# A change to a kernel

A Trainium2 kernel in Tile for eight cores. Each change is traced through the code before it is run; then its result is given, and at the end why.

## The inputs

From the reference program:

~~~python
D_MODEL = 1024
BATCH = 1
SEQ = 128
DEPTH = 1
DEC_BATCH = 1
DEC_SEQ = 1024
PAST_LEN = 128
GRID_W = 64
POS_BASE = 10000.0
D_SSD = 1024
SSD_HEAD_DIM = 64
SSD_HEADS = D_SSD // SSD_HEAD_DIM
SSD_GROUPS = 2
SSD_HPG = SSD_HEADS // SSD_GROUPS
SSD_STATE = 128
SSD_CONV = 3
SSD_CHUNK = 128
SSD_CONV_DIM = D_SSD + 2 * SSD_GROUPS * SSD_STATE
D_SGU = 1024
SGU_GROUPS = 8
SGU_GROUP_DIM = D_SGU // SGU_GROUPS
SGU_CHUNK = 128
D_FF = 4 * D_MODEL
D_IN_PROJ = D_SSD + SSD_CONV_DIM + 2 * SSD_HEADS + 2 * D_SGU + 2 * D_MODEL
DN_ALPHA = (2.0 * DEPTH) ** 0.25
DN_BETA = (8.0 * DEPTH) ** -0.25
EPS = 1e-5
kernel_name = 'hybrid_ssd_sgu_diffusion_step'
~~~

The reference program's inputs, by name, type and shape, before any split over the cores:

~~~text
x_prompt: bfloat16 [1, 128, 1024]
x_sample: bfloat16 [1, 1024, 1024]
state_ssd_fwd: bfloat16 [1, 1, 16, 64, 128]
state_ssd_bwd: bfloat16 [1, 1, 16, 64, 128]
c: bfloat16 [1, 1024]
c_ctx: bfloat16 [1024]
w_ada: bfloat16 [1, 1024, 6144]
b_ada: bfloat16 [1, 6144]
w_in: bfloat16 [1, 1024, 6688]
conv_w: bfloat16 [1, 3, 1536]
conv_b: bfloat16 [1, 1536]
dt_bias_fwd: bfloat16 [1, 16]
dt_bias_bwd: bfloat16 [1, 16]
a_log_fwd: bfloat16 [1, 16]
a_log_bwd: bfloat16 [1, 16]
d_skip: bfloat16 [1, 16]
ssd_norm_w: bfloat16 [1, 1024]
sgu_ln_g: bfloat16 [1, 1024]
sgu_ln_b: bfloat16 [1, 1024]
w_spatial: bfloat16 [1, 8, 128, 128]
b_spatial: bfloat16 [1, 8, 128]
w_proj_a: bfloat16 [1, 1024, 1024]
w_proj_b: bfloat16 [1, 1024, 1024]
w_out: bfloat16 [1, 1024, 1024]
ln1_g: bfloat16 [1, 1024]
ln1_b: bfloat16 [1, 1024]
w_ff1: bfloat16 [1, 1024, 4096]
w_ff2: bfloat16 [1, 4096, 1024]
ln2_g: bfloat16 [1, 1024]
ln2_b: bfloat16 [1, 1024]
~~~

## The kernel

This version passes the check below.

~~~python
import numpy as np
import ml_dtypes
import concourse.bass as bass
from concourse import mybir
BF = mybir.dt.bfloat16
F32 = mybir.dt.float32
AF = mybir.ActivationFunctionType
ALU = mybir.AluOpType
AX = mybir.AxisListType
GRP = [list(range(8))]
ds = bass.ds
ALPHA = float(2.0 ** 0.25)
EPS = 1e-5
T = 1152
NT = 144
HT = 72
SO = 1
PO = 1027
TW = 1156
def input_shard_spec():
    return {}
def _consts():
    c = np.zeros((128, 3 * 128 + 36 + 512), np.float32)
    c[:, 0:128] = np.eye(128)
    j = np.arange(128)
    c[:, 128:256] = (j[:, None] <= j[None, :])
    c[:, 256:384] = (j[:, None] >= j[None, :])
    for q in range(108):
        c[q, 384 + q % 36] = -1.0
    m = np.where(c[:, 128:256] > 0, 0.0, -30000.0)
    c[:, 420:676] = np.concatenate([m, m], 1)
    c[:, 676:932] = np.concatenate([m.T, m.T], 1)
    q = 256
    omega = (1.0 / (10000.0 ** (np.arange(q, dtype=np.float32) / q))).astype(np.float32)
    r = np.arange(16, dtype=np.float32)[:, None] * omega
    col = np.arange(64, dtype=np.float32)[:, None] * omega
    p = np.zeros((80, 2048), np.float32)
    p[0:16, 0:512] = np.concatenate([np.sin(r), np.cos(r)], -1)
    p[16:80, 512:1024] = np.concatenate([np.sin(col), np.cos(col)], -1)
    t = np.arange(1024)
    p[t // 64, 1024 + t] = 1.0
    p[16 + t % 64, 1024 + t] = 1.0
    return c.astype(ml_dtypes.bfloat16), p.astype(ml_dtypes.bfloat16)
def kernel(tc, ins, outs):
    nc = tc.nc
    pe, act, dve, pool, sp = nc.tensor, nc.scalar, nc.vector, nc.gpsimd, nc.sync
    cst, post = _consts()
    cst_d = nc.inline_tensor(cst, name="cst_tab")
    pos_d = nc.inline_tensor(post, name="pos_tab")
    pid = nc.partition_id()
    from contextlib import ExitStack
    def mm(out, lhsT, rhs, start, stop, **kw):
        return pe.matmul(out, lhsT, rhs, start=start, stop=stop, **kw)
    def bc(ap, shape):
        return ap.to_broadcast(shape)
    win = ins["w_in"][0].rearrange("(k p) n -> p k n", p=128)
    wada = ins["w_ada"][0].rearrange("(k p) n -> p k n", p=128)
    SYNC = mybir.DependencyInfo(mybir.DependencyClass.Sync, mybir.DependencyReason.DATA)
    st = ExitStack()
    with st:
        P = st.enter_context(tc.tile_pool(name="P", bufs=1))
        PS = st.enter_context(tc.tile_pool(name="PS", bufs=8, space=bass.MemoryType.PSUM))
        W = st.enter_context(tc.tile_pool(name="W", bufs=4))
        X = st.enter_context(tc.tile_pool(name="X", bufs=1))
        cnt = [0]
        def sm(shape=(128, 512), dt=F32):
            cnt[0] += 1
            return PS.tile(list(shape), dt, name="sm%d" % cnt[0], tag="sm")
        def pt(name, shape, dt=BF, pool_=None, tag=None):
            return (pool_ or P).tile(list(shape), dt, name=name, tag=tag or name)
        mall1 = pt("mall1", [128, 8, 4], F32)
        mall2 = pt("mall2", [128, 8, 8], F32)
        strecv = pt("strecv", [128, 8, 18], F32)
        bcr = pt("bcr", [128, 8, 288])
        sa = pt("sa", [128, 8, 288])
        ra = pt("ra", [128, 8, 288])
        sb = pt("sb", [128, 8, 288])
        rb = pt("rb", [128, 8, 288])
        hsend = pt("hsend", [128, 256])
        hr = pt("hr", [128, 8, 256])
        cst_ = ExitStack()
        cc = cst_.enter_context(
            tc.collective(
                replica_groups=GRP,
                shared_outs=[mall1[:], mall2[:], strecv[:], bcr[:], ra[:], rb[:], hr[:]],
                sems=7,
            )
        )
        sems = list(cc.sems)
        def gather(i, out, in_, pat="R p f -> S p R f"):
            inc = cc.remote_dma_broadcast_einops(out, in_, remote_sem=sems[i], repeat=pat)
            cc.wait_inc(sems[i], inc, acquire=[out])
        def a2a(i, out, in_):
            inc = cc.remote_dma_broadcast_einops(out, in_, remote_sem=sems[i], rearrange="R p S f -> S p R f")
            cc.wait_inc(sems[i], inc, acquire=[out])
        A = tc.tile_pool(name="A", bufs=1)
        a = A.__enter__()
        queue = []
        def bulk(out, in_):
            d = sp.dma_start(out=out, in_=in_)
            if len(queue) >= 3:
                tc.add_manual_dep(d.ins, queue[-3].ins.name, SYNC, reason="few loads in flight")
            queue.append(d)
        man = ExitStack()
        ET = mybir.EngineType
        man.enter_context(tc.manual_schedule(engines={ET.PE, ET.Activation, ET.DVE, ET.Pool}))
        cs = pt("cs", [128, 932])
        crow = pt("crow", [16, 128])
        act.dma_start(out=cs[:, 0:420], in_=cst_d[:, 0:420])
        act.dma_start(out=crow[0:8, :], in_=ins["c_ctx"].rearrange("(k p) -> k p", p=128))
        act.dma_start(out=crow[8:16, :], in_=ins["c"][0].rearrange("(k p) -> k p", p=128))
        algf = pt("algf", [128, 32], BF)
        for i, n in enumerate(["fwd", "bwd"]):
            act.dma_start(out=algf[:, 16 * i : 16 * i + 16], in_=bc(ins["a_log_" + n][:, :], [128, 16]))
        ada = W.tile([128, 8, 1024], BF, name="ada", tag="w")
        bulk(ada[:, :, 0:256], wada[:, :, ds(pid * 256, 256)])
        pos = pt("pos", [80, 2048], BF, a, tag="Hb")
        bulk(pos[:], pos_d[:])
        bada = pt("bada", [1, 768], BF)
        pool.dma_start(out=bada[:, 0:256], in_=ins["b_ada"][:, ds(pid * 256, 256)])
        xraw = pt("xraw", [128, 9, 1024], BF, X, tag="S4")
        xsv = ins["x_sample"][0].rearrange("(c p) f -> p c f", p=128)
        bulk(xraw[:, 8, :], ins["x_prompt"][0])
        for i in range(4):
            bulk(xraw[:, 2 * i : 2 * i + 2, :], xsv[:, 2 * i : 2 * i + 2, :])
        wblk = {}
        offs = {"x": pid * 128 + 1024, "u": pid * 128 + 2592, "z": pid * 128, "ga": pid * 128 + 4640, "gb": pid * 128 + 5664}
        def ldblk(n):
            wblk[n] = pt("w_" + n, [128, 8, 128], BF, a)
            bulk(wblk[n][:], win[:, :, ds(offs[n], 128)])
        ldblk("x")
        wC = pt("wC", [128, 8, 256], BF, a, tag="xst")
        bulk(ada[:, :, 768:1024], win[:, :, 2048:2304])
        bulk(wC[:], win[:, :, 2304:2560])
        wv = pt("wv", [128, 8, 132], BF, a)
        bulk(wv[:, :, 0:128], win[:, :, ds(pid * 128 + 3616, 128)])
        bulk(wv[:, :, 128:130], win[:, :, ds(pid * 2 + 2560, 2)])
        bulk(wv[:, :, 130:132], win[:, :, ds(pid * 2 + 2576, 2)])
        ldblk("u")
        bulk(ada[:, :, 256:768], wada[:, :, ds(pid * 512 + 2048, 512)])
        ldblk("z")
        xown = pt("xown", [128, 1024], BF, a, tag="zs")
        bulk(xown[:], ins["x_sample"][0, ds(pid * 128, 128), :])
        xownp = pt("xownp", [16, 1024], BF, a, tag="G")
        bulk(xownp[:], ins["x_prompt"][0, ds(pid * 16, 16), :])
        pown = pt("pown", [80, 128], BF, a)
        bulk(pown[:], pos_d[:, ds(1024 + pid * 128, 128)])
        ldblk("ga")
        ldblk("gb")
        sp.dma_start(out=cs[:, 420:932], in_=cst_d[:, 420:932])
        h0 = pt("h0", [128, 2, 128], BF, a)
        for i, n in enumerate(["fwd", "bwd"]):
            sp.dma_start(out=h0[:, i, :], in_=ins["state_ssd_" + n][0, 0][ds(pid * 2, 2)].rearrange("h p n -> (h p) n"))
        wsp = pt("wsp", [128, 128], BF)
        sp.dma_start(out=wsp[:], in_=ins["w_spatial"][0, ds(pid, 1)].squeeze(0))
        bln = pt("bln", [128, 128], BF)
        sp.dma_start(out=bln[:], in_=bc(ins["sgu_ln_b"][:, ds(pid * 128, 128)], [128, 128]))
        bsp = pt("bsp", [1, 128], BF)
        sp.dma_start(out=bsp[:], in_=ins["b_spatial"][0, ds(pid, 1), :])
        R2 = pt("R2", [40, 128], BF)
        for i, n in enumerate(["ssd_norm_w", "ln1_g", "ln1_b", "ln2_g", "ln2_b"]):
            sp.dma_start(out=R2[8 * i : 8 * i + 8, :], in_=ins[n][0].rearrange("(k p) -> k p", p=128))
        l2 = pt("l2", [HT, 2, 1024], BF)
        for i, n in enumerate(["ln2_g", "ln2_b"]):
            sp.dma_start(out=l2[:, i, :], in_=bc(ins[n][:, :], [HT, 1024]))
        def wload(t, src):
            for i in range(4):
                bulk(t[:, 2 * i : 2 * i + 2, :], src[:, 2 * i : 2 * i + 2, :])
            return t
        wi = [0]
        def wslot(src):
            wi[0] += 1
            return wload(W.tile([128, 8, 1024], BF, name="wsl%d" % wi[0], tag="w"), src)
        kv = lambda ap: ap.rearrange("(k p) n -> p k n", p=128)
        f1v = kv(ins["w_ff1"][0])
        f2v = ins["w_ff2"][0].rearrange("(s k p) n -> s p k n", p=128, k=8)
        f1c = lambda i: f1v[:, :, 1024 * i : 1024 * i + 1024]
        w_pb = wslot(kv(ins["w_proj_b"][0]))
        w_pa = wslot(kv(ins["w_proj_a"][0]))
        w_o = wslot(kv(ins["w_out"][0]))
        w_f1 = [wslot(f1c(0))]
        w_f1.append(wload(X.tile([128, 8, 1024], BF, name="wf11", tag="S4"), f1c(1)))
        ident = cs[:, 0:128]
        U, L, S = cs[:, 128:256], cs[:, 256:384], cs[0:108, 384:420]
        U32 = pt("U32", [128, 128], F32)
        L32 = pt("L32", [128, 128], F32)
        O32 = pt("O32", [128, 128], F32)
        oD = pt("oD", [128, 128], BF)
        ones1 = pt("ones1", [1, 128], BF)
        warm = a.tile([128, 512], BF, name="warm", tag="yt", bufs=2)
        dve.memset(warm[:], 0.0)
        dve.memset(ones1[:], 1.0)
        dve.memset(O32[:], 1.0)
        dve.memset(oD[:], 1.0 / 1024)
        mhalf = pt("mhalf", [128, 9], F32)
        dve.memset(mhalf[:], -0.5)
        hT = pt("hT", [128, 8, TW], BF, X, tag="S5")
        pool.memset(hT[:, :, 0:1], 0.0)
        pool.memset(hT[:, :, 1025:1027], 0.0)
        pool.memset(hT[:, :, 1155:1156], 0.0)
        def warmup(n):
            ps = sm()
            for i in range(n):
                mm(ps[:], warm[:, 0:128], warm[:], True, True)
        warmup(6)
        psc = sm((128, 16))
        mm(psc[:], crow[:], ident[0:16, 0:16], True, True)
        sc = pt("sc", [128, 2, 8], BF)
        act.activation(out=sc[:].rearrange("p a k -> p (a k)"), in_=psc[:], func=AF.Silu)
        eaf = pt("eaf", [128, 32], F32)
        act.activation(out=eaf[:], in_=algf[:], func=AF.Exp)
        warmup(6)
        cols2 = []
        def modcols(i, c0, nb, all_):
            ps = sm((128, 16))
            for b in range(nb):
                o = c0 + 128 * b
                mm(ps[:, 2 * b : 2 * b + 2], bada[:, o : o + 128], ones1[:, 0:2], True, False)
                for k in range(8):
                    mm(ps[:, 2 * b : 2 * b + 2], ada[:, k, o : o + 128], sc[:, :, k], False, k == 7)
            col = pt("mcol%d" % i, [128, 2 * nb], F32)
            dve.tensor_copy(out=col[:], in_=ps[:, 0 : 2 * nb])
            if i == 0:
                gather(i, all_[:], col[:])
            else:
                cols2.append(col)
            return all_[:].rearrange("p r (b t) -> p (r b) t", t=2)
        mod1 = modcols(0, 0, 2, mall1)
        warmup(3)
        R = pt("R", [21, 128], BF)
        pool.dma_start(out=R[0:3, :], in_=ins["conv_w"][0][:, ds(pid * 128, 128)])
        pool.dma_start(out=R[15:16, :], in_=ins["conv_b"][:, ds(pid * 128, 128)])
        for t in range(3):
            pool.dma_start(out=R[3 + 4 * t : 7 + 4 * t, :], in_=ins["conv_w"][0][t, 1024:1536].rearrange("(q p) -> q p", p=128))
        pool.dma_start(out=R[16:20, :], in_=ins["conv_b"][0, 1024:1536].rearrange("(q p) -> q p", p=128))
        pool.dma_start(out=R[20:21, :], in_=ins["sgu_ln_g"][:, ds(pid * 128, 128)])
        dtb = pt("dtb", [128, 4], BF)
        for i, n in enumerate(["fwd", "bwd"]):
            pool.dma_start(out=dtb[:, 2 * i : 2 * i + 2], in_=bc(ins["dt_bias_" + n][:, ds(pid * 2, 2)], [128, 2]))
        dsk = pt("dsk", [128, 1], BF)
        for h in range(2):
            pool.dma_start(out=dsk[64 * h : 64 * h + 64, :], in_=bc(ins["d_skip"][:, ds(pid * 2 + h, 1)], [64, 1]))
        pool.dma_start(out=bada[:, 256:768], in_=ins["b_ada"][:, ds(2048 + pid * 512, 512)])
        PIECES = ((0, 512, SO), (512, 512, SO + 512), (1024, 128, PO))
        def block(w):
            bs = [sm() for _ in range(3)]
            for k in range(8):
                for b, (t0, n, o) in zip(bs, PIECES):
                    mm(b[:, 0:n], w[:, k, :], hT[:, k, o : o + n], k == 0, k == 7)
            return bs
        def piece(w, i):
            t0, n, o = PIECES[i]
            b = sm()
            for k in range(8):
                mm(b[:, 0:n], w[:, k, :], hT[:, k, o : o + n], k == 0, k == 7)
            return b
        pc = pt("pc", [128, 64], F32)
        sc1 = pt("sc1", [128, 8, 2], F32)
        dve.tensor_scalar(out=sc1[:], in0=mod1[:, 8:16, :], scalar1=1.0, scalar2=None, op0=ALU.add)
        tq = {}
        def xtr(h, k):
            b = tq[h, k] = sm()
            for c in range(4):
                mm(b[:, 128 * c : 128 * c + 128], xraw[:, 4 * h + c, 128 * k : 128 * k + 128], ident, c == 0, False, skip_group_check=True)
            mm(b[:], pos[:, 128 * k : 128 * k + 128], pos[:, 1024 + 512 * h : 1536 + 512 * h], False, True, skip_group_check=True)
        def modulate(on_act, o, n, src, k, t):
            if on_act:
                act.activation(out=hT[:, k, o : o + n], in_=src, func=AF.Identity, scale=sc1[:, k, t : t + 1], bias=mod1[:, k, t : t + 1])
            else:
                dve.tensor_scalar(out=hT[:, k, o : o + n], in0=src, scalar1=sc1[:, k, t : t + 1], scalar2=mod1[:, k, t : t + 1], op0=ALU.mult, op1=ALU.add)
        def x_block(i, k):
            t0, n, o = PIECES[i]
            mm(bx[i][:, 0:n], wblk["x"][:, k, :], hT[:, k, o : o + n], k == 0, k == 7)
        bp = [sm() for _ in range(2)]
        for k in range(8):
            mm(bp[k // 4][:, 128 * (k % 4) : 128 * (k % 4) + 128], xraw[:, 8, 128 * k : 128 * k + 128], ident, True, True)
        for k in range(6):
            xtr(0, k)
        for k in range(6, 8):
            modulate(k % 2, SO, 512, tq[0, k - 6][:], k - 6, 1)
            xtr(0, k)
        for k in range(2, 6):
            modulate(k % 2, SO, 512, tq[0, k][:], k, 1)
        for k in range(4):
            modulate(1, PO, 128, bp[0][:, 128 * k : 128 * k + 128], k, 0)
            modulate(0, PO, 128, bp[1][:, 128 * k : 128 * k + 128], k + 4, 0)
        bx = [sm()]
        for k in range(8):
            xtr(1, k)
            if k < 2:
                modulate(k % 2, SO, 512, tq[0, 6 + k][:], 6 + k, 1)
            if k > 1:
                x_block(0, k - 2)
            modulate(k % 2, SO + 512, 512, tq[1, k][:], k, 1)
        x_block(0, 6)
        x_block(0, 7)
        bx.append(sm())
        for k in range(8):
            x_block(1, k)
        psR = sm((128, 64))
        mm(psR[:, 0:21], R[:], ident[0:21, 0:21], True, True)
        dve.tensor_copy(out=pc[:, 0:21], in_=psR[:, 0:21])
        hown = pt("hown", [128, 8, 148], BF, a)
        dve.tensor_copy(out=hown[:, :, 0:130], in_=hT[:, :, ds(pid * 128, 130)])
        bx.append(piece(wblk["x"], 2))
        dve.tensor_copy(out=hown[:, :, 130:148], in_=hT[:, :, ds(pid * 16 + PO - 1, 18)])
        dve.tensor_copy(out=U32[:], in_=U)
        dve.tensor_copy(out=L32[:], in_=L)
        psb = []
        for half in range(2):
            ps = sm()
            for i in range(2):
                q = 2 * half + i
                for k in range(8):
                    mm(ps[:, 148 * i : 148 * i + 148], (ada[:, k, 768 + 128 * q : 896 + 128 * q] if q < 2 else wC[:, k, 128 * q - 256 : 128 * q - 128]), hown[:, k, :], k == 0, k == 7)
            psb.append(ps)
        cw = lambda b, t: pc[:, (t if b == 0 else 2 + 4 * t + b) : (t if b == 0 else 2 + 4 * t + b) + 1]
        cb = lambda b: pc[:, 15 + b : 16 + b]
        sgg = pc[:, 20:21]
        cv = pt("cv", [128, T], F32, a)
        xc = pt("xc", [128, T], BF, a)
        for b, (t0, n, o) in zip(bx, PIECES):
            act.activation(out=cv[:, t0 : t0 + n], in_=b[:, 0:n], func=AF.Identity, scale=cw(0, 1), bias=cb(0))
        def tap(lo, n, b, o, t):
            dve.scalar_tensor_tensor(out=cv[:, lo : lo + n], in0=b[:, o : o + n], scalar=cw(0, t), in1=cv[:, lo : lo + n], op0=ALU.mult, op1=ALU.add)
        bcsend = pt("bcsend", [128, 8, 288], BF, P, tag="sa")
        bcv = bcsend[:].rearrange("p (g s) (w x) -> p g s w x", g=2, w=2)
        tb = [a.tile([128, 146], F32, name="cvb%d" % q, tag="cvb", bufs=4) for q in range(4)]
        for q in range(4):
            o = 148 * (q % 2)
            act.activation(out=tb[q][:], in_=psb[q // 2][:, o + 1 : o + 147], func=AF.Identity, scale=cw(1 + q, 1), bias=cb(1 + q))
        for b, (t0, n, o) in zip(bx, PIECES):
            tap(t0 + 1, n - 1, b, 0, 0)
            tap(t0, n - 1, b, 1, 2)
        tap(512, 1, bx[0], 511, 0)
        tap(511, 1, bx[1], 0, 2)
        for q in range(4):
            o = 148 * (q % 2)
            for tp in (0, 2):
                dve.scalar_tensor_tensor(out=tb[q][:], in0=psb[q // 2][:, o + tp : o + tp + 146], scalar=cw(1 + q, tp), in1=tb[q][:], op0=ALU.mult, op1=ALU.add)
        for lo, hi in ((0, 512), (512, T)):
            act.activation(out=xc[:, lo:hi], in_=cv[:, lo:hi], func=AF.Silu)
        for q in range(4):
            s = a.tile([128, 146], BF, name="sil%d" % q, tag="sil", bufs=2)
            act.activation(out=s[:], in_=tb[q][:], func=AF.Silu)
            dve.tensor_copy(out=bcv[:, q % 2, :, q // 2, 0:128], in_=bc(s[:, 0:128].unsqueeze(1), [128, 4, 128]))
            dve.tensor_copy(out=bcv[:, q % 2, :, q // 2, 128:144], in_=bc(s[:, 130:146].unsqueeze(1), [128, 4, 16]))
        a2a(2, bcr[:], bcsend[:])
        xa = pt("xa", [128, 8, NT], BF)
        xah = xa[:].rearrange("p k (a x) -> p k a x", a=2)
        for g in range(2):
            b = sm()
            for k in range(4):
                f = slice(512 * g + 128 * k, 512 * g + 128 * k + 128)
                mm(b[:, 128 * k : 128 * k + 128], xown[:, f], ident, True, False, skip_group_check=True)
                mm(b[:, 128 * k : 128 * k + 128], pos[:, f], pown[:], False, True, skip_group_check=True)
            act.activation(out=xah[:, 4 * g : 4 * g + 4, :, 0:64], in_=b[:].rearrange("p (k a x) -> p k a x", k=4, a=2), func=AF.Copy, scale=ALPHA)
        b = sm()
        for k in range(8):
            mm(b[:, 16 * k : 16 * k + 16], xownp[:, 128 * k : 128 * k + 128], ident[0:16, 0:16], True, True)
        act.activation(out=xah[:, :, :, 64:72], in_=b[:, 0:128].rearrange("p (k a x) -> p k a x", k=8, a=2), func=AF.Copy, scale=ALPHA)
        groups = ((0, 4), (4, 4), (8, 1))
        xt = pt("xt", [128, 9, 128], BF, a, tag="hown")
        for c0, n in groups:
            ps = sm()
            for c in range(n):
                mm(ps[:, 128 * c : 128 * c + 128], xc[:, 128 * (c0 + c) : 128 * (c0 + c) + 128], ident, True, True)
            act.copy(out=xt[:, c0 : c0 + n].rearrange("p c n -> p (c n)"), in_=ps[:, 0 : 128 * n])
        v = pt("v", [128, 9, 128], BF, a)
        dtr = pt("dtr", [128, 2, 9, 2], F32, a)
        dtbf = pt("dtbf", [128, 4], F32)
        dve.tensor_copy(out=dtbf[:], in_=dtb[:])
        dsf = pt("dsf", [128, 1], F32)
        dve.tensor_copy(out=dsf[:], in_=dsk[:])
        vvs = []
        for g in range(3):
            b = sm()
            for i in range(3):
                c = 3 * g + i
                o = SO + 128 * c if c < 8 else PO
                for k in range(8):
                    mm(b[:, 132 * i : 132 * i + 132], hT[:, k, o : o + 128], wv[:, k, :], k == 0, k == 7)
            vv = b[:, 0:396].rearrange("p (c n) -> p c n", c=3)
            for d in range(2):
                dve.tensor_tensor(out=dtr[:, d, 3 * g : 3 * g + 3], in0=vv[:, :, 128 + 2 * d : 130 + 2 * d], in1=bc(dtbf[:, 2 * d : 2 * d + 2].unsqueeze(1), [128, 3, 2]), op=ALU.add)
            vvs.append(vv)
        f36 = lambda t: t[:].rearrange("p d c h -> p (d c h)")
        dt = pt("dt", [128, 2, 9, 2], F32, a)
        act.activation(out=f36(dt), in_=f36(dtr), func=AF.Softplus)
        xst = pt("xst", [128, 2, 9, 128], BF, a)
        xdt = pt("xdt", [128, 2, 9, 128], BF, a, tag="cv")
        Bt = pt("Bt", [128, 9, 128], BF, a)
        G = pt("G", [128, 9, 128], BF, a)
        def wx(eng, dst, wt, d, c0, n):
            eng.tensor_tensor(out=dst[:, d, c0 : c0 + n].rearrange("p c (h q) -> p c h q", h=2), in0=xt[:, c0 : c0 + n].rearrange("p c (h q) -> p c h q", h=2), in1=bc(wt[:, d, c0 : c0 + n].unsqueeze(3), [128, n, 2, 64]), op=ALU.mult)
        def decays(d, h):
            t = a.tile([128, 64, 8], F32, name="dcx%d%d" % (d, h), tag=(("dcx0", "dcx1"), ("w_x", "w_u"))[d][h])
            pool.tensor_copy(out=t[:], in_=bc(dec[:, d, h, :].unsqueeze(1), [128, 64, 8]))
            return t
        ea = pt("ea", [128, 4], F32)
        for d in range(2):
            dve.tensor_copy(out=ea[:, 2 * d : 2 * d + 2], in_=eaf[:, ds(pid * 2 + 16 * d, 2)])
        aa = pt("aa", [128, 2, 9, 2], F32, a)
        for d in range(2):
            dve.tensor_tensor(out=aa[:, d], in0=dt[:, d], in1=bc(ea[:, 2 * d : 2 * d + 2].unsqueeze(1), [128, 9, 2]), op=ALU.mult)
        Bp8 = pt("Bp8", [128, 2, 128], BF, a)
        for w in range(2):
            dve.tensor_copy(out=Bp8[:, w, :].rearrange("p (r t) -> p r t", r=8), in_=bcr[:, :, 144 * w + 128 : 144 * w + 144])
        Bf = lambda c: bcr[:, c, 0:128] if c < 8 else Bp8[:, 0, :]
        Cf = lambda c: bcr[:, c, 144:272] if c < 8 else Bp8[:, 1, :]
        for c0, n in groups:
            ps = sm()
            for c in range(n):
                mm(ps[:, 128 * c : 128 * c + 128], Bf(c0 + c), ident, True, True)
            dve.tensor_copy(out=Bt[:, c0 : c0 + n].rearrange("p c n -> p (c n)"), in_=ps[:, 0 : 128 * n])
        pn = sm((128, 512))
        mm(pn[:, 0:18], U32[:], aa[:, 0].rearrange("p c h -> p (c h)"), True, True)
        mm(pn[:, 18:36], L32[:], aa[:, 1].rearrange("p c h -> p (c h)"), True, True)
        mm(pn[:, 36:72], O32[:], f36(aa), True, True)
        nac = pt("nac", [128, 72], F32, a)
        dve.tensor_copy(out=nac[:], in_=pn[:, 0:72])
        n3 = pt("n3", [128, 108], BF, a)
        r1 = pt("r1", [128, 36], F32, a)
        dve.tensor_copy(out=n3[:, 0:36], in_=nac[:, 0:36])
        dve.tensor_tensor(out=r1[:], in0=nac[:, 0:36], in1=n3[:, 0:36], op=ALU.subtract)
        dve.tensor_copy(out=n3[:, 36:72], in_=r1[:])
        dve.tensor_tensor(out=n3[:, 72:108], in0=r1[:], in1=n3[:, 36:72], op=ALU.subtract)
        dec = pt("dec", [128, 2, 2, 8], F32, a)
        pool.memset(dec[:, :, :, 0:1], 0.0)
        act.activation(out=dec[:, 0, :, 1:8], in_=nac[:, 36:50].rearrange("p (c h) -> p h c", h=2), func=AF.Exp, scale=-1.0)
        act.activation(out=dec[:, 1, :, 1:8], in_=nac[:, 56:70].rearrange("p (c h) -> p h c", h=2)[:, :, ::-1], func=AF.Exp, scale=-1.0)
        de = pt("de", [128, 36], F32, a)
        dve.tensor_tensor(out=de[:], in0=nac[:, 0:36], in1=nac[:, 36:72], op=ALU.subtract)
        act.activation(out=de[:], in_=de[:], func=AF.Exp)
        wst = pt("wst", [128, 2, 9, 2], BF, a)
        dve.tensor_tensor(out=f36(wst), in0=f36(dt), in1=de[:], op=ALU.mult)
        for d in range(2):
            for c0, n in groups:
                wx(pool, xdt, dt, d, c0, n)
        for c0, n in groups:
            ps = sm()
            for c in range(n):
                mm(ps[:, 128 * c : 128 * c + 128], Bf(c0 + c), Cf(c0 + c), True, True)
            act.copy(out=G[:, c0 : c0 + n].rearrange("p c n -> p (c n)"), in_=ps[:, 0 : 128 * n])
        for g, vv in enumerate(vvs):
            act.activation(out=v[:, 3 * g : 3 * g + 3, :], in_=vv[:, :, 0:128], func=AF.Gelu)
        u = pt("u", [128, T], BF, a)
        for b, (t0, n, o) in zip(block(wblk["u"]), PIECES):
            act.activation(out=u[:, t0 : t0 + n], in_=b[:, 0:n], func=AF.Gelu)
        for d in range(2):
            for c0, n in groups:
                wx(dve, xst, wst, d, c0, n)
        n3T = pt("n3T", [108, 128], BF, a)
        j3T = pt("j3T", [108, 128], BF, a)
        p3 = sm((108, 128))
        mm(p3[:], n3[:], ident, True, True)
        dve.tensor_copy(out=n3T[:], in_=p3[:])
        dve.tensor_scalar(out=j3T[:], in0=p3[:], scalar1=-1.0, scalar2=None, op0=ALU.mult)
        vst = pt("vst", [128, 9, 6], F32, a)
        for c in range(9):
            dve.bn_stats(out=vst[:, c, :], in_=v[:, c, :])
        vmv = pt("vmv", [128, 9, 2], F32, a)
        for c in range(9):
            dve.bn_aggr(out=vmv[:, c, :], in_=vst[:, c, :])
        vsq = pt("vsq", [128, 9], F32, a)
        dve.tensor_tensor(out=vsq[:], in0=vmv[:, :, 0], in1=vmv[:, :, 0], op=ALU.mult)
        dve.tensor_tensor(out=vmv[:, :, 1], in0=vmv[:, :, 1], in1=vsq[:], op=ALU.add)
        mod2 = modcols(1, 256, 4, mall2)
        dcs = [decays(d, h) for d in range(2) for h in range(2)]
        gather(3, strecv[:], vmv[:].rearrange("p c s -> p (c s)"))
        gather(1, mall2[:], cols2[0][:])
        gv = [t[:, :, 144:288].rearrange("p s (a x) -> p s a x", a=2) for t in (sa, sb)]
        def gate(w, i):
            b = piece(wblk["gb" if w else "ga"], i)
            t0, m, o = PIECES[i]
            s0 = t0 // 128
            if m == 512:
                act.activation(out=gv[w][:, s0 : s0 + 4, :, 0:64], in_=b[:, 0:m].rearrange("p (s a x) -> p s a x", s=4, a=2), func=AF.Tanh, scale=0.5)
            else:
                act.activation(out=gv[w][:, :, :, 64:72], in_=b[:, 0:m].rearrange("p (s a x) -> p s a x", s=8, a=2), func=AF.Tanh, scale=0.5)
        S4 = S.rearrange("p (d c h) -> p d c h", d=2, c=9)
        pbt, EAt, Et = {}, {}, {}
        def pb_a(c):
            pb = pbt[c] = sm()
            for d in range(2):
                for h in range(2):
                    q = 2 * d + h
                    i = d * 18 + c * 2 + h
                    mm(pb[:, 128 * q : 128 * q + 128], bc(S[:, i : i + 1], [108, 128]), n3T[:], q == 0, False, skip_group_check=True)
            if c < 8:
                EA = EAt[c] = a.tile([128, 4, 128], BF, name="EA%d" % c, tag="EA", bufs=4)
                act.activation(out=EA[:].rearrange("p q i -> p (q i)"), in_=pb[:], func=AF.Exp)
        def pb_b(c):
            pb = pbt[c]
            mm(pb[:].rearrange("p (d h i) -> p d h i", d=2, h=2), j3T[:], bc(S4[:, :, c, :].unsqueeze(3), [108, 2, 2, 128]), False, False, skip_group_check=True)
            mm(pb[:], ident, cs[:, 420:932], False, True, skip_group_check=True)
            E = Et[c] = a.tile([128, 4, 128], BF, name="E%d" % c, tag="E", bufs=4)
            act.activation(out=E[:].rearrange("p q i -> p (q i)"), in_=pb[:], func=AF.Exp)
        def muls(c):
            if c < 8:
                (pool if c > 1 else dve).tensor_tensor(out=EAt[c][:], in0=EAt[c][:], in1=bc(Cf(c).unsqueeze(1), [128, 4, 128]), op=ALU.mult)
            dve.tensor_tensor(out=Et[c][:], in0=Et[c][:], in1=bc(G[:, c, :].unsqueeze(1), [128, 4, 128]), op=ALU.mult)
        pb_a(0)
        gate(1, 0)
        Hb = pt("HB", [128, 2, 2, 512], BF, a, tag="Hb")
        for d in range(2):
            for h in range(2):
                ss = sm()
                sv = ss[:].rearrange("p (e c) -> p e c", c=8)
                hq = slice(64 * h, 64 * h + 64)
                mm(sv[:, :, 0], h0[:, d, :], ident[:, hq], True, True)
                for s in range(7):
                    c = s if d == 0 else 7 - s
                    mm(sv[:, :, s + 1], Bt[:, c, :], xst[:, d, c, hq], True, True)
                dcx = dcs.pop(0) if dcs else decays(d, h)
                dve.tensor_tensor_scan(out=Hb[:, d, h, :], data0=dcx[:].rearrange("p e c -> p (e c)"), data1=ss[:], initial=0.0, op0=ALU.mult, op1=ALU.add)
        pb_a(1)
        pb_b(0)
        gate(1, 1)
        pb_b(1)
        gate(1, 2)
        Hv = Hb[:].rearrange("p d h (e c) -> p d h e c", c=8)
        def ydst(base, c0, n):
            t = base[:, :, 0:144].rearrange("p s (a x) -> p s a x", a=2)
            return t[:, c0 : c0 + n, :, 0:64] if n == 4 else t[:, :, :, 64:72]
        def ysrc(t, n):
            return t.rearrange("p (s a x) -> p s a x", s=4 if n == 4 else 8, a=2)
        zs = pt("zs", [128, T], BF, a)
        def z_piece(i):
            t0, n, o = PIECES[i]
            b = piece(wblk["z"], i)
            act.activation(out=zs[:, t0 : t0 + n], in_=b[:, 0:n], func=AF.Tanh, scale=0.5)
            dve.scalar_tensor_tensor(out=zs[:, t0 : t0 + n], in0=zs[:, t0 : t0 + n], scalar=1.0, in1=b[:, 0:n], op0=ALU.add, op1=ALU.mult)
        pys = {}
        def y_c(c):
            if c % 4 == 0:
                pys[c // 4] = sm()
            py = pys[c // 4]
            steps = 4 if c < 8 else 2
            for si in range(steps):
                d = si % 2
                for h in range(2):
                    o = py[64 * h : 64 * h + 64, 128 * (c % 4) : 128 * (c % 4) + 128]
                    hq = slice(64 * h, 64 * h + 64)
                    if si < 2:
                        mm(o, xdt[:, d, c, hq], Et[c][:, 2 * d + h, :], si == 0, si == steps - 1)
                    else:
                        mm(o, Hv[:, d, h, :, c if d == 0 else 7 - c], EAt[c][:, 2 * d + h, :], False, si == steps - 1)
            if c in (3, 7, 8):
                c0, n = groups[(3, 7, 8).index(c)]
                yt = a.tile([128, 512], BF, name="yt%d" % c0, tag="yt", bufs=2)
                w = 128 * n
                dve.scalar_tensor_tensor(out=yt[:, 0:w], in0=xc[:, 128 * c0 : 128 * c0 + w], scalar=dsf[:], in1=py[:, 0:w], op0=ALU.mult, op1=ALU.add)
                dve.tensor_tensor(out=ydst(sa, c0, n), in0=ysrc(yt[:, 0:w], n), in1=ysrc(zs[:, 128 * c0 : 128 * c0 + w], n), op=ALU.mult)
        def sgu_stats():
            mv = pt("mv", [128, 18], F32, a)
            dve.tensor_reduce(out=mv[:], in_=strecv[:].rearrange("p r c -> p c r"), axis=AX.X, op=ALU.add)
            dve.tensor_scalar(out=mv[:], in0=mv[:], scalar1=0.125, scalar2=None, op0=ALU.mult)
            var = pt("var", [128, 9], F32, a)
            dve.tensor_tensor(out=var[:], in0=mv[:, 0:18:2], in1=mv[:, 0:18:2], op=ALU.mult)
            dve.tensor_tensor(out=var[:], in0=mv[:, 1:18:2], in1=var[:], op=ALU.subtract)
            dve.tensor_scalar(out=var[:], in0=var[:], scalar1=0.0, scalar2=EPS, op0=ALU.max, op1=ALU.add)
            pool.tensor_tensor(out=var[:], in0=var[:], in1=mhalf[:], op=ALU.pow)
            nmr = pt("nmr", [128, 9], F32, a)
            dve.scalar_tensor_tensor(out=nmr[:], in0=mv[:, 0:18:2], scalar=-1.0, in1=var[:], op0=ALU.mult, op1=ALU.mult)
            vn = pt("vn", [128, 9, 128], BF, a, tag="vq")
            ps = sm()
            mm(ps[:, 0:128], wsp[:], ident, True, True)
            WT = pt("WT", [128, 128], BF)
            act.copy(out=WT[:], in_=ps[:, 0:128])
            mm(ps[:, 128:256], bln[:], WT[:], True, False)
            mm(ps[:, 128:256], ones1[:], bsp[:], False, True)
            Tm = pt("Tm", [128, 128], F32)
            act.copy(out=Tm[:], in_=ps[:, 128:256])
            return vn, nmr, var, WT, Tm
        def normalise(g):
            for c in range(3 * g, 3 * g + 3):
                act.activation(out=vn[:, c, :], in_=v[:, c, :], func=AF.Identity, scale=var[:, c : c + 1], bias=nmr[:, c : c + 1])
        def sgu(c0, n):
            ps = sm()
            for c in range(n):
                mm(ps[:, 128 * c : 128 * c + 128], vn[:, c0 + c, :], WT[:], True, True)
            sg = a.tile([128, 512], BF, name="sg%d" % c0, tag="yt", bufs=2)
            w = 128 * n
            dve.scalar_tensor_tensor(out=sg[:, 0:w].rearrange("p (c i) -> p c i", c=n), in0=ps[:, 0:w].rearrange("p (c i) -> p c i", c=n), scalar=sgg, in1=bc(Tm[:].unsqueeze(1), [128, n, 128]), op0=ALU.mult, op1=ALU.add)
            dve.tensor_tensor(out=ydst(sb, c0, n), in0=ysrc(sg[:, 0:w], n), in1=ysrc(u[:, 128 * c0 : 128 * c0 + w], n), op=ALU.mult)
        for c in range(9):
            if c > 1:
                pb_b(c)
            if c + 2 < 9:
                pb_a(c + 2)
            muls(c)
            if c:
                y_c(c - 1)
            if c < 3:
                z_piece(c)
            if 4 <= c <= 6:
                gate(0, c - 4)
            if c == 0:
                vn, nmr, var, WT, Tm = sgu_stats()
            if 1 <= c <= 3:
                normalise(c - 1)
            if 3 <= c <= 5:
                sgu(*groups[c - 3])
            if c == 5:
                a2a(6, rb[:], sb[:])
        y_c(8)
        a2a(5, ra[:], sa[:])
        ps = sm()
        for d in range(2):
            mm(ps[:, 128 * d : 128 * d + 128], xst[:, d, 8, :], Bt[:, 8, :], True, True)
        act.copy(out=hsend[:], in_=ps[:, 0:256])
        gather(4, hr[:], hsend[:])
        psR = sm((128, 64))
        mm(psR[:, 0:40], R2[:], ident[0:40, 0:40], True, True)
        dve.tensor_copy(out=pc[:, 21:61], in_=psR[:, 0:40])
        nw, l1g, l1b = (pc[:, 21 + 8 * i : 29 + 8 * i] for i in range(3))
        man.close()
        cst_.close()
        A.__exit__(None, None, None)
        w_f1.append(wload(X.tile([128, 8, 1024], BF, name="wf12", tag="S5"), f1c(2)))
        Bp = st.enter_context(tc.tile_pool(name="Bp", bufs=1, reuse_waits="tile"))
        w_f1.append(wload(Bp.tile([128, 8, 1024], BF, name="wf13", tag="wf13"), f1c(3)))
        w_f2 = [wslot(f2v[i]) for i in range(4)]
        def bt(name, shape, dt=BF, tag=None, bufs=1):
            return Bp.tile(list(shape), dt, name=name, tag=tag or name, bufs=bufs)
        H8 = [128, 8, HT]
        def expand(name, src):
            t = bt(name, H8, BF)
            pool.tensor_copy(out=t[:, :, 0:64], in_=bc(src[:, :, 1:2], [128, 8, 64]))
            pool.tensor_copy(out=t[:, :, 64:72], in_=bc(src[:, :, 0:1], [128, 8, 8]))
            return t
        s2 = pt("s2", [128, 8, 2], F32)
        t2 = pt("t2", [128, 8, 2], F32)
        dve.tensor_scalar(out=s2[:], in0=mod2[:, 16:24, :], scalar1=1.0, scalar2=None, op0=ALU.add)
        dve.tensor_tensor(out=t2[:], in0=s2[:], in1=bc(l1b.unsqueeze(2), [128, 8, 2]), op=ALU.mult)
        dve.tensor_tensor(out=t2[:], in0=t2[:], in1=mod2[:, 8:16, :], op=ALU.add)
        dve.tensor_tensor(out=s2[:], in0=s2[:], in1=bc(l1g.unsqueeze(2), [128, 8, 2]), op=ALU.mult)
        ag = pt("ag", [128, 16], F32)
        dve.tensor_scalar(out=ag[:], in0=pc[:, 29:45], scalar1=ALPHA, scalar2=None, op0=ALU.mult)
        gt1 = expand("gt1", mod2[:, 0:8, :])
        gt2 = expand("gt2", mod2[:, 24:32, :])
        def half(t, w, i, k=None):
            o = 144 * w + HT * i
            return t[:, :, o : o + HT] if k is None else t[:, k, o : o + HT]
        def dense(w, rhs):
            bs = [sm(), sm()]
            for f in range(8):
                o = HT * (f % 4)
                for k in range(8):
                    mm(bs[f // 4][:, o : o + HT], w[:, k, 128 * f : 128 * f + 128], rhs(k), k == 0, k == 7)
            return [(b[:, 0 : 4 * HT].rearrange("p (f t) -> p f t", f=4), slice(4 * j, 4 * j + 4)) for j, b in enumerate(bs)]
        m2t = pt("m2t", [128, 2, 8, HT], F32, tag="bcr")
        gbh = rb[:, :, 144:288]
        dve.tensor_scalar(out=gbh, in0=gbh, scalar1=0.5, scalar2=0.5, op0=ALU.mult, op1=ALU.add)
        def proj_b(i):
            for pv, fs in dense(w_pb, lambda k: half(rb, 0, i, k)):
                dve.tensor_tensor(out=m2t[:, i, fs, :], in0=pv, in1=half(rb, 1, i)[:, fs, :], op=ALU.mult)
        proj_b(0)
        proj_b(1)
        ysq = bt("ysq", [128, 8, NT], BF, tag="sq", bufs=2)
        dve.tensor_tensor(out=ysq[:], in0=ra[:, :, 0:144], in1=ra[:, :, 0:144], op=ALU.mult)
        ps = sm()
        for k in range(8):
            mm(ps[:, 0:NT], oD[:], ysq[:, k, :], k == 0, k == 7)
        rs = bt("rs", [128, NT], F32)
        dve.tensor_scalar(out=rs[:], in0=ps[:, 0:NT], scalar1=4 * EPS, scalar2=None, op0=ALU.add)
        act.activation(out=rs[:], in_=rs[:], func=AF.Sqrt, scale=4.0)
        dve.reciprocal(out=rs[:], in_=rs[:])
        yn = bt("yn", [128, 8, NT], BF, tag="ff1")
        for i in range(2):
            pool.tensor_tensor(out=half(yn, 0, i), in0=half(ra, 0, i), in1=bc(nw.unsqueeze(2), H8), op=ALU.mult)
        gars = bt("gars", [128, 8, NT], BF)
        dve.scalar_tensor_tensor(out=gars[:], in0=ra[:, :, 144:288], scalar=1.0, in1=bc(rs[:].unsqueeze(1), [128, 8, NT]), op0=ALU.add, op1=ALU.mult)
        mg = bt("mg", [128, 8, NT])
        def proj_a(i):
            m1 = bt("m1%d" % i, H8, F32, tag="tm", bufs=2)
            for pv, fs in dense(w_pa, lambda k: half(yn, 0, i, k)):
                dve.tensor_tensor(out=m1[:, fs, :], in0=pv, in1=half(gars, 0, i)[:, fs, :], op=ALU.mult)
                dve.tensor_tensor(out=half(mg, 0, i)[:, fs, :], in0=m1[:, fs, :], in1=m2t[:, i, fs, :], op=ALU.add)
        def resid(outs_, gt, res, xp, i, sq=None):
            tmp = bt("tm%s" % cnt[0], H8, F32, tag="tm", bufs=2)
            for pv, fs in outs_:
                dve.tensor_tensor(out=tmp[:, fs, :], in0=pv, in1=gt[:, fs, :], op=ALU.mult)
                dve.tensor_tensor(out=half(xp, 0, i)[:, fs, :], in0=tmp[:, fs, :], in1=half(res, 0, i)[:, fs, :], op=ALU.add)
                if sq is not None:
                    act.activation(out=sq[:, fs, :], in_=half(xp, 0, i)[:, fs, :], func=AF.Square)
        x1 = bt("x1", [128, 8, NT])
        h2 = bt("h2", [128, 8, NT])
        x1a = bt("x1a", [128, 8, NT])
        t2x = expand("t2x", t2)
        s2x = expand("s2x", s2)
        def ln1(i):
            sq = bt("lsq%d" % i, H8, BF, tag="sq", bufs=2)
            resid(dense(w_o, lambda k: half(mg, 0, i, k)), gt1, xa, x1, i, sq)
            ps = sm()
            for k in range(8):
                mm(ps[:, 0:HT], oD[:], half(x1, 0, i, k), k == 0, k == 7)
            for k in range(8):
                mm(ps[:, HT : 2 * HT], oD[:], sq[:, k, :], k == 0, k == 7)
            mn = bt("mn%d" % i, [128, HT], BF)
            vr = bt("vr%d" % i, [128, HT], F32)
            act.copy(out=mn[:], in_=ps[:, 0:HT])
            m2_ = bt("mq%d" % i, [128, HT], F32)
            act.activation(out=m2_[:], in_=ps[:, 0:HT], func=AF.Square)
            dve.tensor_tensor(out=vr[:], in0=ps[:, HT : 2 * HT], in1=m2_[:], op=ALU.subtract)
            dve.tensor_scalar(out=vr[:], in0=vr[:], scalar1=0.0, scalar2=EPS, op0=ALU.max, op1=ALU.add)
            rb = bt("rb%d" % i, [128, HT], F32)
            act.activation(out=vr[:], in_=vr[:], func=AF.Sqrt)
            dve.reciprocal(out=rb[:], in_=vr[:])
            xh = bt("xh%d" % i, H8, BF)
            dve.tensor_tensor(out=xh[:], in0=half(x1, 0, i), in1=bc(mn[:].unsqueeze(1), H8), op=ALU.subtract)
            dve.tensor_tensor(out=xh[:], in0=xh[:], in1=bc(rb[:].unsqueeze(1), H8), op=ALU.mult)
            t = bt("ht%d" % i, H8, BF, tag="ht")
            dve.tensor_tensor(out=t[:], in0=xh[:], in1=s2x[:], op=ALU.mult)
            dve.tensor_tensor(out=half(h2, 0, i), in0=t[:], in1=t2x[:], op=ALU.add)
            for k in range(8):
                pool.tensor_scalar(out=half(x1a, 0, i, k), in0=xh[:, k, :], scalar1=ag[:, k : k + 1], scalar2=ag[:, 8 + k : 9 + k], op0=ALU.mult, op1=ALU.add)
        proj_a(0)
        ln1(0)
        proj_a(1)
        ln1(1)
        ff = [bt("ff%d" % i, [128, 32, HT]) for i in range(2)]
        def ff1(s, i):
            for pv, fs in dense(w_f1[s], lambda k: half(h2, 0, i, k)):
                rl = bt("rl%d" % cnt[0], [128, 4, HT], BF, tag="rl", bufs=3)
                act.activation(out=rl[:], in_=pv, func=AF.Relu)
                dve.tensor_tensor(out=ff[i][:, 8 * s + fs.start : 8 * s + fs.stop, :], in0=rl[:], in1=rl[:], op=ALU.mult)
        def ff2(i):
            bs = [sm(), sm()]
            steps = [(s, k, f) for s in range(3) for k in range(8) for f in range(8)]
            steps += [(3, k, f) for g in range(2) for k in range(8) for f in range(4 * g, 4 * g + 4)]
            for s, k, f in steps:
                o = HT * (f % 4)
                mm(bs[f // 4][:, o : o + HT], w_f2[s][:, k, 128 * f : 128 * f + 128], ff[i][:, 8 * s + k, :],
                   s == 0 and k == 0 and f % 4 == 0, s == 3 and k == 7, skip_group_check=True)
            return [(b[:, 0 : 4 * HT].rearrange("p (f t) -> p f t", f=4), slice(4 * j, 4 * j + 4)) for j, b in enumerate(bs)]
        x2 = bt("x2", [128, 8, NT], BF, tag="mg")
        fin = [bt("fin%d" % i, [HT, 2, 512], BF, tag=("gars", "gbh")[i]) for i in range(2)]
        def out_half(i):
            resid(ff2(i), gt2, x1a, x2, i)
            bs = []
            stt = bt("stt%d" % i, [HT, 2, 6], F32)
            for j in range(2):
                ps = sm()
                for k in range(4):
                    mm(ps[0:HT, 128 * k : 128 * k + 128], half(x2, 0, i, 4 * j + k), ident, True, True)
                dve.bn_stats(out=stt[:, j, :], in_=ps[0:HT, :])
                bs.append(ps)
            mvr = bt("mvr%d" % i, [HT, 2], F32)
            dve.bn_aggr(out=mvr[:], in_=stt[:].rearrange("p j s -> p (j s)"))
            r = bt("r%d" % i, [HT, 1], F32)
            dve.tensor_scalar(out=r[:], in0=mvr[:, 1:2], scalar1=EPS, scalar2=None, op0=ALU.add)
            act.activation(out=r[:], in_=r[:], func=AF.Sqrt)
            dve.reciprocal(out=r[:], in_=r[:])
            nmr2 = bt("nmr2%d" % i, [HT, 1], F32)
            dve.scalar_tensor_tensor(out=nmr2[:], in0=mvr[:, 0:1], scalar=-1.0, in1=r[:], op0=ALU.mult, op1=ALU.mult)
            t = bt("ft%d" % i, [HT, 2, 512], BF)
            dve.tensor_scalar(out=t[:, 0], in0=bs[0][0:HT, :], scalar1=mvr[:, 0:1], scalar2=r[:], op0=ALU.subtract, op1=ALU.mult)
            act.activation(out=t[:, 1], in_=bs[1][0:HT, :], func=AF.Identity, scale=r[:], bias=nmr2[:])
            for j in range(2):
                c = slice(512 * j, 512 * j + 512)
                dve.tensor_tensor(out=t[:, j], in0=t[:, j], in1=l2[:, 0, c], op=ALU.mult)
                dve.tensor_tensor(out=fin[i][:, j], in0=t[:, j], in1=l2[:, 1, c], op=ALU.add)
                gather(2 * i + j, xr[i][:, j], fin[i][:, j])
            for j in range(2):
                c = slice(512 * j, 512 * j + 512)
                sp.dma_start(out=ov[i][:, :, c], in_=xr[i][0:64, j])
                sp.dma_start(out=op[i][:, :, c], in_=xr[i][64:72, j])
        ff1(0, 0)
        ff1(1, 0)
        ff1(0, 1)
        ff1(1, 1)
        for s in (2, 3):
            for i in range(2):
                ff1(s, i)
        for d in range(2):
            sp.dma_start(out=outs[2 + d][0, 0].rearrange("(r h) p n -> (h p) r n", h=2), in_=hr[:, :, 128 * d : 128 * d + 128])
        xr = [X.tile([HT, 2, 8, 512], BF, name="xr%d" % i, tag="S%d" % (4 + i)) for i in range(2)]
        ov = outs[1][0].rearrange("(r a p) f -> a p r f", a=2, p=64)
        op = outs[0][0].rearrange("(r a p) f -> a p r f", a=2, p=8)
        with tc.collective(replica_groups=GRP, shared_outs=[xr[0][:], xr[1][:]], sems=4) as cc:
            sems = list(cc.sems)
            for i in range(2):
                out_half(i)
~~~

## The check

Each version is built for the chip and then run in the instruction-level simulator with its race detector on. The run must end, and the outputs must be finite and agree with the reference within bounds. A version can fail by a data race, a semaphore race, a deadlock, NaN or inf, wrong values, a read of memory that it has not written, or a refusal by the build. The simulator fills memory that was never written with NaN and refuses most reads of bytes that still belong to an earlier tile. Tile gives a tile its slot at its first write; tiles of one tag take their slots in the order in which the code first writes them, while other ready work may be reordered; a deadlock over slots is found when the kernel is built.

## Change 1, to the kernel above

~~~diff
--- before.py
+++ after.py
@@ -314,6 +314,15 @@
                 for k in range(8):
                     mm(ps[:, 148 * i : 148 * i + 148], (ada[:, k, 768 + 128 * q : 896 + 128 * q] if q < 2 else wC[:, k, 128 * q - 256 : 128 * q - 128]), hown[:, k, :], k == 0, k == 7)
             psb.append(ps)
+        vvs = []
+        for g in range(3):
+            b = sm()
+            for i in range(3):
+                c = 3 * g + i
+                o = SO + 128 * c if c < 8 else PO
+                for k in range(8):
+                    mm(b[:, 132 * i : 132 * i + 132], hT[:, k, o : o + 128], wv[:, k, :], k == 0, k == 7)
+            vvs.append(b[:, 0:396].rearrange("p (c n) -> p c n", c=3))
         cw = lambda b, t: pc[:, (t if b == 0 else 2 + 4 * t + b) : (t if b == 0 else 2 + 4 * t + b) + 1]
         cb = lambda b: pc[:, 15 + b : 16 + b]
         sgg = pc[:, 20:21]
@@ -346,19 +355,18 @@
             dve.tensor_copy(out=bcv[:, q % 2, :, q // 2, 0:128], in_=bc(s[:, 0:128].unsqueeze(1), [128, 4, 128]))
             dve.tensor_copy(out=bcv[:, q % 2, :, q // 2, 128:144], in_=bc(s[:, 130:146].unsqueeze(1), [128, 4, 16]))
         a2a(2, bcr[:], bcsend[:])
-        xa = pt("xa", [128, 8, NT], BF)
-        xah = xa[:].rearrange("p k (a x) -> p k a x", a=2)
-        for g in range(2):
-            b = sm()
-            for k in range(4):
-                f = slice(512 * g + 128 * k, 512 * g + 128 * k + 128)
-                mm(b[:, 128 * k : 128 * k + 128], xown[:, f], ident, True, False, skip_group_check=True)
-                mm(b[:, 128 * k : 128 * k + 128], pos[:, f], pown[:], False, True, skip_group_check=True)
-            act.activation(out=xah[:, 4 * g : 4 * g + 4, :, 0:64], in_=b[:].rearrange("p (k a x) -> p k a x", k=4, a=2), func=AF.Copy, scale=ALPHA)
-        b = sm()
-        for k in range(8):
-            mm(b[:, 16 * k : 16 * k + 16], xownp[:, 128 * k : 128 * k + 128], ident[0:16, 0:16], True, True)
-        act.activation(out=xah[:, :, :, 64:72], in_=b[:, 0:128].rearrange("p (k a x) -> p k a x", k=8, a=2), func=AF.Copy, scale=ALPHA)
+        v = pt("v", [128, 9, 128], BF, a)
+        dtr = pt("dtr", [128, 2, 9, 2], F32, a)
+        dtbf = pt("dtbf", [128, 4], F32)
+        dve.tensor_copy(out=dtbf[:], in_=dtb[:])
+        dsf = pt("dsf", [128, 1], F32)
+        dve.tensor_copy(out=dsf[:], in_=dsk[:])
+        for g, vv in enumerate(vvs):
+            for d in range(2):
+                dve.tensor_tensor(out=dtr[:, d, 3 * g : 3 * g + 3], in0=vv[:, :, 128 + 2 * d : 130 + 2 * d], in1=bc(dtbf[:, 2 * d : 2 * d + 2].unsqueeze(1), [128, 3, 2]), op=ALU.add)
+        f36 = lambda t: t[:].rearrange("p d c h -> p (d c h)")
+        dt = pt("dt", [128, 2, 9, 2], F32, a)
+        act.activation(out=f36(dt), in_=f36(dtr), func=AF.Softplus)
         groups = ((0, 4), (4, 4), (8, 1))
         xt = pt("xt", [128, 9, 128], BF, a, tag="hown")
         for c0, n in groups:
@@ -366,27 +374,7 @@
             for c in range(n):
                 mm(ps[:, 128 * c : 128 * c + 128], xc[:, 128 * (c0 + c) : 128 * (c0 + c) + 128], ident, True, True)
             act.copy(out=xt[:, c0 : c0 + n].rearrange("p c n -> p (c n)"), in_=ps[:, 0 : 128 * n])
-        v = pt("v", [128, 9, 128], BF, a)
-        dtr = pt("dtr", [128, 2, 9, 2], F32, a)
-        dtbf = pt("dtbf", [128, 4], F32)
-        dve.tensor_copy(out=dtbf[:], in_=dtb[:])
-        dsf = pt("dsf", [128, 1], F32)
-        dve.tensor_copy(out=dsf[:], in_=dsk[:])
-        vvs = []
-        for g in range(3):
-            b = sm()
-            for i in range(3):
-                c = 3 * g + i
-                o = SO + 128 * c if c < 8 else PO
-                for k in range(8):
-                    mm(b[:, 132 * i : 132 * i + 132], hT[:, k, o : o + 128], wv[:, k, :], k == 0, k == 7)
-            vv = b[:, 0:396].rearrange("p (c n) -> p c n", c=3)
-            for d in range(2):
-                dve.tensor_tensor(out=dtr[:, d, 3 * g : 3 * g + 3], in0=vv[:, :, 128 + 2 * d : 130 + 2 * d], in1=bc(dtbf[:, 2 * d : 2 * d + 2].unsqueeze(1), [128, 3, 2]), op=ALU.add)
-            vvs.append(vv)
-        f36 = lambda t: t[:].rearrange("p d c h -> p (d c h)")
-        dt = pt("dt", [128, 2, 9, 2], F32, a)
-        act.activation(out=f36(dt), in_=f36(dtr), func=AF.Softplus)
+        ub = block(wblk["u"])
         xst = pt("xst", [128, 2, 9, 128], BF, a)
         xdt = pt("xdt", [128, 2, 9, 128], BF, a, tag="cv")
         Bt = pt("Bt", [128, 9, 128], BF, a)
@@ -408,11 +396,6 @@
             dve.tensor_copy(out=Bp8[:, w, :].rearrange("p (r t) -> p r t", r=8), in_=bcr[:, :, 144 * w + 128 : 144 * w + 144])
         Bf = lambda c: bcr[:, c, 0:128] if c < 8 else Bp8[:, 0, :]
         Cf = lambda c: bcr[:, c, 144:272] if c < 8 else Bp8[:, 1, :]
-        for c0, n in groups:
-            ps = sm()
-            for c in range(n):
-                mm(ps[:, 128 * c : 128 * c + 128], Bf(c0 + c), ident, True, True)
-            dve.tensor_copy(out=Bt[:, c0 : c0 + n].rearrange("p c n -> p (c n)"), in_=ps[:, 0 : 128 * n])
         pn = sm((128, 512))
         mm(pn[:, 0:18], U32[:], aa[:, 0].rearrange("p c h -> p (c h)"), True, True)
         mm(pn[:, 18:36], L32[:], aa[:, 1].rearrange("p c h -> p (c h)"), True, True)
@@ -434,6 +417,11 @@
         act.activation(out=de[:], in_=de[:], func=AF.Exp)
         wst = pt("wst", [128, 2, 9, 2], BF, a)
         dve.tensor_tensor(out=f36(wst), in0=f36(dt), in1=de[:], op=ALU.mult)
+        for c0, n in groups:
+            ps = sm()
+            for c in range(n):
+                mm(ps[:, 128 * c : 128 * c + 128], Bf(c0 + c), ident, True, True)
+            act.copy(out=Bt[:, c0 : c0 + n].rearrange("p c n -> p (c n)"), in_=ps[:, 0 : 128 * n])
         for d in range(2):
             for c0, n in groups:
                 wx(pool, xdt, dt, d, c0, n)
@@ -445,7 +433,7 @@
         for g, vv in enumerate(vvs):
             act.activation(out=v[:, 3 * g : 3 * g + 3, :], in_=vv[:, :, 0:128], func=AF.Gelu)
         u = pt("u", [128, T], BF, a)
-        for b, (t0, n, o) in zip(block(wblk["u"]), PIECES):
+        for b, (t0, n, o) in zip(ub, PIECES):
             act.activation(out=u[:, t0 : t0 + n], in_=b[:, 0:n], func=AF.Gelu)
         for d in range(2):
             for c0, n in groups:
@@ -466,6 +454,19 @@
         dve.tensor_tensor(out=vsq[:], in0=vmv[:, :, 0], in1=vmv[:, :, 0], op=ALU.mult)
         dve.tensor_tensor(out=vmv[:, :, 1], in0=vmv[:, :, 1], in1=vsq[:], op=ALU.add)
         mod2 = modcols(1, 256, 4, mall2)
+        xa = pt("xa", [128, 8, NT], BF)
+        xah = xa[:].rearrange("p k (a x) -> p k a x", a=2)
+        for g in range(2):
+            b = sm()
+            for k in range(4):
+                f = slice(512 * g + 128 * k, 512 * g + 128 * k + 128)
+                mm(b[:, 128 * k : 128 * k + 128], xown[:, f], ident, True, False, skip_group_check=True)
+                mm(b[:, 128 * k : 128 * k + 128], pos[:, f], pown[:], False, True, skip_group_check=True)
+            act.activation(out=xah[:, 4 * g : 4 * g + 4, :, 0:64], in_=b[:].rearrange("p (k a x) -> p k a x", k=4, a=2), func=AF.Copy, scale=ALPHA)
+        b = sm()
+        for k in range(8):
+            mm(b[:, 16 * k : 16 * k + 16], xownp[:, 128 * k : 128 * k + 128], ident[0:16, 0:16], True, True)
+        act.activation(out=xah[:, :, :, 64:72], in_=b[:, 0:128].rearrange("p (k a x) -> p k a x", k=8, a=2), func=AF.Copy, scale=ALPHA)
         dcs = [decays(d, h) for d in range(2) for h in range(2)]
         gather(3, strecv[:], vmv[:].rearrange("p c s -> p (c s)"))
         gather(1, mall2[:], cols2[0][:])
~~~

### Trace

1. The diff, hunk by hunk.
 - Hunk 1: the three `vvs` matmul groups (tag "sm", 396 fp32 columns each) move up behind `psb`.
 - Hunk 2: the `xa` block (three "sm" tiles; reads `xown`, `pos`, `pown`, `xownp`) leaves its place after `a2a(2, ...)`; `v`, `dtr`, `dtbf`, `dsf`, `dt` and the Softplus come in there.
 - Hunk 3: the old `v`/`dtr`/`vvs` code goes; `ub = block(wblk["u"])` is issued after `xt`.
 - Hunks 4 and 5: the `Bt` transposes move behind `wst`, and their evacuation moves from DVE to ACT (`act.copy`).
 - Hunk 6: `u` reads `ub`.
 - Hunk 7: the `xa` block reappears after `mod2 = modcols(1, 256, 4, mall2)`.

2. PSUM slots at hunk 1. Tag "sm" has 8 slots, one bank each. Still held are `bx` 0, 1, 2 and `psb` 0, 1, which makes 5; the three `vvs` make 8. `psR` sits between `bx[1]` and `bx[2]`; `dve.tensor_copy(out=pc[:, 0:21], ...)` frees it without needing any `vvs`. The `tq` and `bp` tiles are freed by `modulate`. Eight fit in eight. Each group is 396 × 4 = 1584 bytes, within a bank. `wv` and `hT` are loaded and written earlier.

3. Next tiles: the `xt` groups need `xc`, which comes from the taps and Silu on `bx`; none of that reads `vvs`. ACT runs the `cv` and `tb` Identity calls, the Silus, the Softplus and then the `xt` copies. The Softplus needs `dtr`, which DVE writes after the `bcv` copies from `vvs` already issued on PE. No cycle appears here. `xt` shares tag "hown", and the last `hown` reads are the `psb` matmuls ahead of it.

4. `ub` takes three slots, so `vvs` + `ub` hold 6 until the Gelu calls. Two slots remain. `pn` uses one and is freed by the `nac` copy. `Bt`: ps0 and ps1 take the two, ps2 needs ps0 freed by `act.copy`, which follows `de`'s Exp on ACT; that Exp depends on `pn`, already computed. ACT may read PSUM and write bf16 SBUF by the Trainium skill's PSUM page. `Bt` is first read later, by the state matmuls. This closes.

5. Moved `xa` reads: which buffers do they keep alive longer? `xown` has tag "zs"; `zs` is first written in `z_piece`, after the new position. `pos` has tag "Hb"; `HB` is first written by the scans, also after. `pown` has its own tag. `xa` itself, in pool P, is first read in `resid`. These close.

6. `xownp`: `pt("xownp", [16, 1024], BF, a, tag="G")`. `G = pt("G", [128, 9, 128], BF, a)` takes its name as its tag, so both share tag "G" in pool `a` with `bufs=1`. In the earlier order the `xownp` matmuls stood well before G's first write. Now G's first write is `act.copy(out=G[:, c0 : c0 + n]...)`, and the reads `mm(b[:, 16 * k : 16 * k + 16], xownp[...], ...)` come after `mod2`. Does that close into a cycle?

7. Engines PE, ACT, DVE and Pool are under `tc.manual_schedule`, so their code order stands. The first G copy cannot get a slot until `xownp` is released, and the release depends on all eight `xownp` matmuls. On PE, ahead of those matmuls, stand the rest of the G groups, `p3`, `modcols(1, ...)` and the first two `xa` tiles.
 With 6 slots held by `vvs` and `ub`, G's ps0 and ps1 take the last two once the `Bt` copies free them. ps2, for group (8, 1), needs the release of ps0, which is read by the blocked `act.copy`. The Gelu calls that would free `vvs` and `ub` stand behind that same copy on ACT. PE therefore stops at ps2 and never reaches `xownp`.

8. Cycle: `act.copy` into G → release of `xownp` → `xownp` matmul on PE → ps2's slot → the same `act.copy` or the Gelus behind it on ACT. No DMA or remote semaphore takes part, so arrival times do not alter it. An overwrite of `xownp` is not the mode, since G gets no slot while a reader of `xownp` is outstanding.

9. Remaining places: `dcs` uses tags "w_x" and "w_u"; the `w_u` matmuls now come earlier, well ahead of `decays`. `xdt` has tag "cv", and `cv` is last read by the Silu into `xc`. Both hold.

10. Weighing: PSUM counts and the other shared tags hold. The tag "G" pairing gives a slot cycle certain on every schedule that keeps engine order, and by the task's terms it is found when the kernel is built. The forecast is a deadlock over slots, met before any value is computed.

Verdict before the run: it deadlocks (chance of passing: 3 in 100).

### Result

The version deadlocked.

~~~text
concourse.bass_interp.DeadlockException: Deadlock detected!
Tile G_684 (needed by I-741, InstTensorCopy from kernel.py::432) is waiting for a slot of tag 'G' (without tag= or offset=, a tile's tag is its name) of pool 'A' (bufs=1); all of that tag's slots are held by xownp_167.
Tile sm45_748 (needed by I-749, InstMatmult from kernel.py::53) is waiting for a slot of tag 'sm' of pool 'PS' (bufs=8); all of that tag's slots are held by sm30_499, sm31_524, sm32_549, sm36_654, sm37_655, sm38_656, sm43_736, sm44_742.
Tile wsl4_209 (needed by I-210, InstDMACopy from kernel.py::100) is waiting for a slot of tag 'w' of pool 'W' (bufs=4); all of that tag's slots are held by ada_139, wsl1_194, wsl2_199, wsl3_204.
If the tiles on a line above must be live at the same time, raise bufs= for their tag or give some of them another tag.
Core 0, ins I-213, InstDMACopy from kernel.py::100 deadlocked waiting for instruction I-210, InstDMACopy from kernel.py::100 to complete in instruction I-213
Core 0, ins I-215, InstDMACopy from kernel.py::100 deadlocked waiting for instruction I-211, InstDMACopy from kernel.py::100 to complete in instruction I-215
Core 0, ins I-747, InstTensorCopy from kernel.py::432 deadlocked waiting for instruction I-741, InstTensorCopy from kernel.py::432 to start in instruction I-747
Core 0, ins I-750, InstTensorCopy from kernel.py::432 deadlocked waiting for instruction I-749, InstMatmult from kernel.py::53 to complete in instruction I-750
Core 0, ins I-750, InstTensorCopy from kernel.py::432 deadlocked waiting for instruction I-747, InstTensorCopy from kernel.py::432 to start in instruction I-750
Core 0, ins I-751, InstActivation from kernel.py::434 deadlocked waiting for instruction I-750, InstTensorCopy from kernel.py::432 to start in instruction I-751
Core 0, ins I-752, InstActivation from kernel.py::434 deadlocked waiting for instruction I-751, InstActivation from /
~~~

## Trying a fix

Steps 6 to 8 found this fault: I-741 is the first copy into G_684, refused the slot of tag 'G' that xownp_167 holds, and sm45_748 is the third G bank. A repair can part the two lifetimes; tag "vq" has only `vn`, written after the moved reads.

~~~diff
--- before.py
+++ after.py
@@ -142,5 +142,5 @@
         xown = pt("xown", [128, 1024], BF, a, tag="zs")
         bulk(xown[:], ins["x_sample"][0, ds(pid * 128, 128), :])
-        xownp = pt("xownp", [16, 1024], BF, a, tag="G")
+        xownp = pt("xownp", [16, 1024], BF, a, tag="vq")
         bulk(xownp[:], ins["x_prompt"][0, ds(pid * 16, 16), :])
         pown = pt("pown", [80, 128], BF, a)
~~~

G finds its slot free, so the copies and Gelus on ACT release the PSUM banks and PE reaches the `xownp` matmuls. `vn` is first written in `normalise`, behind them. `xownp` takes 2048 bytes per partition and `vn` 2304, so the pool total stays. `xown` with "zs" and `pos` with "Hb" are also read before reuse. Changed slot order inside pool A, and its reuse by Bp, is the small remaining risk. Chance of passing: 90 in 100.

The patched version passed the check.

The pass confirms that parting the lifetimes of `xownp` and G ends the deadlock, and that no second fault lay behind it for this check; the patched version was not run on a chip. The patch cures the fault and keeps every move of change 1. In exchange, the first write of `vn` now waits for the `xownp` matmuls. Moving only those matmuls ahead of G's first copy is another place to mend, untested.

## Why change 1 failed

The rule is in the message: a tile waits for a slot while all slots of its tag are held. Under `tc.manual_schedule` an engine cannot pass a blocked instruction to reach the reads that would free the slot. Before change 1 the whole `xa` block, `xownp` matmuls included, stood straight after `a2a(2, bcr[:], bcsend[:])`, ahead of any write to G.

On a chip. The build stops while the instructions are being ordered, so no program exists and nothing reaches a chip.

The trace in hindsight. The forecast of a deadlock was right. Step 6 decided it, by finding that `xownp` and `G` share one slot and that the reads now follow the write. Step 7 supplied the other half, the PSUM count that keeps PE from those reads. The patched version's pass settles what steps 2 to 5 and 9 held about the PSUM slots and the other shared tags, since it keeps the moved reads of `xown` and `pos`. The trace did not mention the `wsl4` wait, likely a side effect, as `ada` is last read in the unreached `modcols`.

To carry over. When a block of reads is moved later, look up the tag of every tile it reads and find the first write of the next tile of that tag. If that write now comes first, check whether the engine holding the reads can reach them while the write waits: with the PSUM slots still free, and without any result that stands behind the waiting write.
